# A change to a kernel

A Trainium2 kernel in Tile. Each change is traced through the code before it is run; then its result is given, and at the end why.

## The inputs

From the reference program:

~~~python
D_MODEL = 1024
BATCH = 1
SEQ = 256
DEPTH = 2
D_MIX = D_MODEL
CONV_CH = D_MIX // 4
CONV_K = 31
CONV_IN = 2 * CONV_CH
MLA_NOPE = 64
MLA_ROPE = 32
MLA_V = 64
MLA_QK = MLA_NOPE + MLA_ROPE
MLA_OUT = D_MIX // 2
MLA_HEADS = MLA_OUT // MLA_V
MLA_Q_LORA = D_MODEL // 4
MLA_KV_LORA = D_MODEL // 8
MLA_IN = MLA_Q_LORA + MLA_KV_LORA + MLA_ROPE
ROPE_THETA = 10000.0
Q_BLOCK = 128
RWKV_HEAD = 64
RWKV_CH = D_MIX - CONV_CH - MLA_OUT
RWKV_HEADS = RWKV_CH // RWKV_HEAD
DECAY_LORA = 64
ICLR_LORA = 64
GATE_LORA = 128
RWKV_IN = 3 * RWKV_CH + DECAY_LORA + ICLR_LORA + GATE_LORA
IN_COLS = CONV_IN + MLA_IN + RWKV_IN
D_FF = ((8 * D_MODEL // 3 + 127) // 128) * 128
N_EXPERTS = 8
TOP_K = 2
MOE_FF = 7 * D_MODEL // 2
MOE_BLOCK = 256
N_DENSE = (DEPTH + 1) // 2
N_MOE = DEPTH // 2
N_MOD = 6
RMS_EPS = 1e-6
LN_EPS = 1e-5
RWKV_GN_EPS = 64e-5
kernel_name = 'hybrid_parallel_group_block'
~~~

The reference program's inputs, by name, type and shape:

~~~text
x: float32 [1, 256, 1024]
c: float32 [1, 1024]
positions: int32 [1, 256]
ada_w: float32 [1024, 6144]
ada_b: float32 [6144]
ada_layer_bias: float32 [2, 6144]
norm1_g: float32 [2, 1024]
norm2_g: float32 [2, 1024]
w_in: float32 [2, 1024, 1952]
w_out: float32 [2, 1024, 1024]
conv_w: float32 [2, 31, 256]
conv_b: float32 [2, 256]
conv_ln_g: float32 [2, 256]
conv_ln_b: float32 [2, 256]
mla_q_norm_g: float32 [2, 256]
mla_w_uq: float32 [2, 256, 768]
mla_kv_norm_g: float32 [2, 128]
mla_w_ukv: float32 [2, 128, 1024]
qk_norm_q: float32 [2, 96]
qk_norm_k: float32 [2, 96]
rwkv_mu: float32 [2, 1024]
rwkv_w0: float32 [2, 256]
rwkv_w_up: float32 [2, 64, 256]
rwkv_a0: float32 [2, 256]
rwkv_a_up: float32 [2, 64, 256]
rwkv_g_up: float32 [2, 128, 256]
rwkv_k_k: float32 [2, 256]
rwkv_k_a: float32 [2, 256]
rwkv_r_k: float32 [2, 4, 64]
rwkv_ln_g: float32 [2, 256]
rwkv_ln_b: float32 [2, 256]
ffn_w_gate: float32 [1, 1024, 2816]
ffn_w_up: float32 [1, 1024, 2816]
ffn_w_down: float32 [1, 2816, 1024]
moe_router: float32 [1, 1024, 8]
moe_w_gate: float32 [1, 8, 1024, 3584]
moe_w_up: float32 [1, 8, 1024, 3584]
moe_w_down: float32 [1, 8, 3584, 1024]
~~~

## The kernel

This version passes the check below. Parts that the changes do not touch are left out, as marked.

~~~python
import math
from contextlib import ExitStack
import concourse.bass as bass
import concourse.tile as tile
from concourse import mybir
from concourse._compat import with_exitstack
F32 = mybir.dt.float32
F32R = mybir.dt.float32r
BF16 = mybir.dt.bfloat16
I32 = mybir.dt.int32
AF = mybir.ActivationFunctionType
OP = mybir.AluOpType
AX = mybir.AxisListType
PSUM = bass.MemoryType.PSUM
P = 128
T = 256
D = 1024
KD = 8
L = 2
NE = 8
FF = 2816
NFF = FF // 256
MFF = 3584
NG = MFF // 512
# ... lines 25 to 34 left out
HB = 1
# ... lines 36 to 49 left out
WSPLIT = (100, 2)
OSPL = (100, 3)
E_X = (0, 0)
E_Z = (1, 1)
E_R = (1, 0)
E_N = (1, 2)
E_P = (1, 2)
E_Q = (1, 1)
E_T = (0, 0)
E_K = (0, 0)
E_A = (1, 1)
KNOBS = dict(CONV_P=(0, 4, 8, 12, 16), CONV_V=(9, 10, 11, 12, 13, 14, 15, 16), WSPLIT=(2, 3, 4, 100), OSPL=(2, 3, 4, 100), DEPTH_H=(2, 3), ADA_P=(0, 1, 2, 3, 4, 5), AH=(1, 2), LPRE=(2, 3, 4),
             E_X=(0, 1), E_Z=(0, 1), E_R=(0, 1, 2), E_N=(0, 1, 2), E_P=(0, 1, 2), E_Q=(0, 1, 2), E_T=(0, 1), E_K=(0, 1), E_A=(0, 1))
# ... lines 63 to 69 stand in the diff
        ("lb", 48), ("n1", 8), ("n2", 8), ("qn", 2), ("kvn", 1), ("gq", 1), ("gk", 1), ("gr", 64), ("mu", 8), ("a0", 2), ("kk", 2),
        ("ka", 2), ("rk", 2)]
VO, _o = {}, 0
for _n, _w in _VEC:
    VO[_n] = (_o, _w)
    _o += _w
NV = _o
_CST = [("mA", 256), ("mcum", 129), ("lev", 160), ("id32", 32), ("hones", 2), ("ifr", 16)]
CO, _o = {}, 0
for _n, _w in _CST:
    CO[_n] = (_o, _w)
    _o += _w
NC_ = _o
# ... lines 83 to 85 left out
def trunk(ctx: ExitStack, tc: tile.TileContext, A, out, dbg=None, stop=None, soff=0):
    nc = tc.nc
    V, S, G, PE = nc.vector, nc.scalar, nc.gpsimd, nc.tensor
    cst = ctx.enter_context(tc.tile_pool(name="cst", bufs=1))
    big = ctx.enter_context(tc.tile_pool(name="big", bufs=1))
    spl = ctx.enter_context(tc.tile_pool(name="spl", bufs=3))
    sm = ctx.enter_context(tc.tile_pool(name="sm", bufs=2))
    dr = ctx.enter_context(tc.tile_pool(name="dr", bufs=1, space=bass.MemoryType.DRAM))
    ring = ctx.enter_context(tc.tile_pool(name="ring", bufs=RING))
    ps = ctx.enter_context(tc.tile_pool(name="ps", bufs=1, space=PSUM))
    PB = {"mm": 2, "at": 2, "r0": 1, "r1": 1, "pt": 1, "cv": 1}
    FREE4 = ("r0", "r1", "pt", "cv")
    rot = [0]
    def bank(tag, shape, name):
        if tag is None:
            tag = FREE4[rot[0] % 4]
            rot[0] += 1
        return ps.tile(shape, F32, tag=tag, name=name, bufs=PB[tag])
# ... lines 104 to 108 left out
    def wtile(src, n):
        pool, m = rings.pop(0)
        rings.append((pool, m))
        w = pool.tile([P, 2048], F32, tag="w", name="w", bufs=m)
# ... lines 113 to 116 left out
    def drop_ring(pool):
        rings[:] = [r for r in rings if r[0] is not pool]
    def phase_pool(name):
        return tc.tile_pool(name=name, bufs=1, side="right", reuse_waits="tile")
    ccol = cst.tile([P, KD], F32, name="ccol")
    nc.scalar.dma_start(ccol, A["c"])
    x = big.tile([P, 2, D], F32, tag="x", name="x")
# ... lines 124 to 133 left out
    def load_consts():
        cs = big.tile([P, D], F32, tag="cs", name="cs")
        hold.append(cs)
# ... lines 137 to 178 left out
    for l in range(L):
# ... lines 180 to 182 left out
        G.tensor_scalar(g32[:, l], vc(l, "n1", 0, 16), math.sqrt(D), None, OP.mult)
# ... lines 184 to 186 left out
    S.activation(silu, ccol, AF.Tanh, scale=0.5)
    V.tensor_scalar(silu, silu, 0.5, 0.5, OP.mult, OP.add)
    V.tensor_tensor(cpad[:, :, 0], silu, ccol, OP.mult)
    def cond_tiles(ws, tag):
# ... lines 191 to 197 left out
        S.copy(rows[:, :n * P], pb[:, :n * P])
# ... lines 199 to 206 left out
    def ada_rest(pool, a, b):
        for j in range(a, b, 2):
            ws = []
            for i in range(2):
                w = pool.tile([P, D], F32, tag="adw", name="adw", bufs=ADA_B)
                nc.sync.dma_start(w, A["ada"][j + i])
                ws.append(w)
# ... lines 214 to 220 left out
    def gates(l, a):
        pb = bank("pt", [P, 512], "pgate")
        PE.transpose(pb[0:8, 0:P], mod[:, l, a:a + 8], ident)
        g_ = sm.tile([P, T], F32, tag="F", name="g8")[0:8, 0:P]
        S.copy(g_, pb[0:8, 0:P])
        nc.gpsimd.dma_start(grows[l][a // 24], g_)
    def gate_row(l, a, tag):
        t_ = big.tile([P, D], F32, tag=tag, name="g" + tag)
        nc.gpsimd.dma_start(t_, grows[l][a // 24].rearrange("a b -> (a b)").unsqueeze(0).to_broadcast([P, D]))
# ... lines 230 to 233 left out
    def rope_tables():
# ... lines 235 to 255 left out
        for lim, op, dd in ((math.pi, OP.is_gt, -2 * math.pi), (-math.pi, OP.is_lt, 2 * math.pi)):
# ... lines 257 to 265 left out
    def splitw(src, n=1024, shape=None, eng=None, pool=None):
        wh = (pool or spl).tile([P, 1024], F32R, tag="wh", name="wh", bufs=3 if pool in (None, spl) else MSPL)
        wl = wls[0].tile([P, 1024], F32R, tag="wl", name="wl", bufs=wls[1])
        h = wh[:, :n]
        lo = wl[:, :n]
        if shape is not None:
            h = h.rearrange("p (a b) -> p a b", a=shape[0])
            lo = lo.rearrange("p (a b) -> p a b", a=shape[0])
        S.copy(h, src)
        if eng is G and GH > 1:
            a = shape[0] if shape else n
            for i in range(GH):
                c_ = slice(i * a // GH, (i + 1) * a // GH)
# ... lines 279 to 283 left out
        PE.matmul(o, aH, bH, start=start, stop=False)
        PE.matmul(o, aH, bL, start=False, stop=False)
        PE.matmul(o, aL, bH, start=False, stop=stop)
    def squares(xn, ss, t, hf):
        c_ = slice(hf * 512, (hf + 1) * 512)
        S.activation(xn[:, t, c_], x[:, t, c_], AF.Square, accum_out=ss[:, t, hf:hf + 1])
    def norm_front(xn, ss):
        rs = sm.tile([P, 2], F32, tag="rs", name="rs")
        for t in range(2):
            V.tensor_scalar(rs[:, t:t + 1], ss[:, t, 0:1], ss[:, t, 1:2], D * RMS_EPS, OP.add, OP.add)
# ... lines 294 to 296 left out
        for kp in range(4):
            pt = bank(FREE4[kp], [P, 2, T], "pxT")
            for t in range(2):
                for kk in range(2):
                    k = 2 * kp + kk
                    PE.transpose(pt[:, kk, t * P:(t + 1) * P], xn[:, t, k * P:(k + 1) * P], ident)
            xT.append(pt)
        return xT
    def modulate(out_, in_, l, a, k, act=None):
        g, sh = mod[:, l, a + 8 + k:a + 9 + k], mod[:, l, a + k:a + k + 1]
        if k % 2 if act is None else act:
# ... lines 308 to 310 left out
    def norm_k(xT, l, a, k, hH, hL, act=None):
        F = sm.tile([P, T], F32, tag="F", name="F")
        modulate(F, xT[k // 2][:, k % 2], l, a, k, act)
        S.copy(hH[:, k], F)
        V.tensor_tensor(hL[:, k], F, hH[:, k].bitcast(F32), OP.subtract)
    def new_xn():
        return big.tile([P, 2, D], F32, tag="xn", name="xn"), sm.tile([P, 2, 2], F32, tag="ss", name="ss")
# ... lines 318 to 331 left out
    def rproj(l, xT, hH, hL, mx):
        puR = [bank(tg, [P, 2, T], "puR") for tg in ("mm", "mm", "at", "at")]
        wr = None
        if l == 0:
            w2 = mx.tile([P, 4, D], F32, tag="MT", name="w2")
        def stage(k):
            ws = []
            for j in (k, 8 + k):
# ... lines 340 to 342 left out
                elif i < 6:
                    tg = ("smA", "cs")[i - 4]
                    w = big.tile([P, D], F32, tag=tg, name=tg)
                else:
                    w = mx.tile([P, D], F32, tag="adw", name="adw", bufs=ADA_B)
                nc.sync.dma_start(w, A["ada"][j])
                ws.append(w)
            pc = cond_tiles(ws, None)
            V.tensor_tensor(mod[:, 0, k:k + 1], pc[:, 0:1], bias[:, 0, k:k + 1], OP.add)
            V.tensor_scalar(mod[:, 0, 8 + k:9 + k], pc[:, 1:2], bias[:, 0, 8 + k:9 + k], g32[:, 0, k:k + 1], OP.add, OP.mult)
            V.tensor_copy(cond[:, k:k + 1], pc[:, 0:1])
            V.tensor_copy(cond[:, 8 + k:9 + k], pc[:, 1:2])
        if l:
            for k in range(KD):
                norm_k(xT, l, 0, k, hH, hL)
            for i in range(4):
                wr = wtile(A["winR"][l, i], 2048)
                for k4 in range(2):
                    WH, WL = splitw(wr[:, k4 * D:(k4 + 1) * D], eng=G if 2 * i + k4 < LPRE else wsel(WSPLIT[l]))
                    for k in range(4 * k4, 4 * k4 + 4):
                        for h in range(2):
                            c_ = slice((k % 4) * 256 + h * P, (k % 4) * 256 + (h + 1) * P)
# ... lines 365 to 370 left out
        for i, tg in enumerate(("gate", "cB")):
            t_ = big.tile([P, 2, 2, T], F32, tag=tg, name="xS")
            for q in range(2):
                (S.copy, V.tensor_copy)[q](t_[:, q], xT[2 * i + q])
                xS.append(t_[:, q])
        stage(0)
        for k in range(KD):
# ... lines 378 to 382 left out
            WH, WL = splitw(wr[:, (k % 2) * D:(k % 2 + 1) * D])
            for i in range(8):
                o = puR[i // 2][:, i % 2]
                c_ = slice(i * P, (i + 1) * P)
# ... lines 387 to 392 left out
    def mixers(l, hH, hL, puR, mx):
# ... lines 394 to 396 left out
        def cp_(e, v=False):
            return V.tensor_copy if e[l] == 1 or e[l] == 0 and v else S.copy
        def rbank(shape, name):
            rr[0] += 1
            return bank(("r0", "r1")[rr[0] % 2], shape, name)
        def thread_r():
            smA = big.tile([P, D], F32, tag="smA", name="smA")
# ... lines 404 to 440 left out
            psS = bank("cv", [P, 512], "psS")
# ... lines 442 to 449 left out
            S.copy(rsx, rs.unsqueeze(2).to_broadcast([P, 8, 64]))
# ... lines 451 to 462 left out
            for j in range(2):
                pc = rbank([P, 2, 129], "pc")
                for c in range(2):
                    PE.matmul(pc[:, c], th1[:, c, j * P:(j + 1) * P], C("mcum"), start=True, stop=True)
                S.activation(Ep[:, j], pc, AF.Exp)
                S.activation(En[:, j], pc, AF.Exp, scale=-1.0)
# ... lines 469 to 514 left out
            psB = bank("cv", [P, 512], "psB")
# ... lines 516 to 520 left out
            S.copy(bsum, psB[:, :8])
# ... lines 522 to 540 left out
            for c in range(2):
                for h in range(4):
                    j, s = divmod(h, 2)
                    hc = c * 4 + h
                    r0 = 64 * s
                    pa = rbank([P, 4, P], "pA")
                    arhs = AR[r0:r0 + 64, j, c].rearrange("p a t -> p (a t)")
                    PE.matmul(pa[:, 0:2].rearrange("p a t -> p (a t)"), bt[r0:r0 + 64, j, c * P:(c + 1) * P], arhs, start=True, stop=True)
                    PE.matmul(pa[:, 2:4].rearrange("p a t -> p (a t)"), kt[r0:r0 + 64, j, c * P:(c + 1) * P], arhs, start=True, stop=True)
# ... lines 550 to 554 left out
            hss = [slice(c * 4, c * 4 + 4) for c in range(2)]
            rt = ("r0", "r1")
            q32 = [slice(32 * i, 32 * i + 32) for i in range(4)]
            NTl, Rr, Tt, Xx = [], [], [], []
            for c in range(2):
# ... lines 560 to 572 left out
                Xx.append(mx.tile([P, 4, 64], F32, tag=f"X{c}", name="X")[:, :, 0:32])
# ... lines 574 to 639 left out
            pS = bank("r0", [P, 2, 64], "pS")
            for h in range(4):
                j, s = divmod(h, 2)
                r = slice(64 * s, 64 * s + 64)
                PE.matmul(pS[r, j], bktok[:, 1, h * 64:(h + 1) * 64], vtok[:, 0, h * 64:(h + 1) * 64], start=True, stop=False)
                PE.matmul(pS[r, j], bktok[:, 0, h * 64:(h + 1) * 64], WU[0][:, 1, h], start=False, stop=True)
            for j in range(2):
                for s in range(2):
                    r = slice(64 * s, 64 * s + 64)
# ... lines 649 to 657 left out
            for c in range(2):
# ... lines 659 to 669 left out
                V.tensor_reduce(st[:, 0:4], py, AX.X, OP.add)
# ... lines 671 to 675 left out
                V.tensor_reduce(st[:, 4:8], ysq, AX.X, OP.add)
# ... lines 677 to 684 left out
        def thread_m():
# ... lines 686 to 696 left out
            pst = bank("pt", [P, 512], "pst")
# ... lines 698 to 714 left out
            S.copy(krT[0:32], pu[0:32, 1])
            kr0 = mx.tile([P, 2, 32], F32, tag="kr0", name="kr0")
            pst = bank("pt", [P, 512], "pst")
            for t in range(2):
                PE.transpose(pst[:, 32 + 32 * t:64 + 32 * t], krT[0:32, t * P:(t + 1) * P], ident[0:32, 0:32])
            S.copy(kr0, pst[:, 32:96].rearrange("p (t d) -> p t d", t=2))
# ... lines 721 to 735 left out
            r1 = r12[:, 0]
# ... lines 737 to 745 left out
            rope(krr[:, 0:1], kr0[:, 0:1], tb[:, 1, 0], 1, r1[:, 0:1], r2[:, 0:1])
            rope(krr[:, 1:2], kr0[:, 1:2], tb[:, 1, 1], 1, r1[:, 0:1], r2[:, 0:1])
# ... lines 748 to 752 left out
            for t in range(2):
                for hf in range(2):
                    pq = bank("at", [P, 512], "pq")
# ... lines 756 to 759 left out
                    pk = bank("at", [P, 512], "pk")
# ... lines 761 to 765 left out
                V.tensor_reduce(s8[:, 0, t], j1, AX.X, OP.add)
                rope(q[:, t, :, 64:96], q[:, t, :, 64:96], tb[:, 0, t], 8, r1, r2)
# ... lines 768 to 770 left out
                V.tensor_reduce(s8[:, 1, t], j2, AX.X, OP.add)
# ... lines 772 to 780 left out
            def head_a(h):
                if h % 4 == 0:
                    kf = mx.tile([P, 2, 4, 96], F32, tag="kf", name="kf")
                    qk["kf"] = kf
                    for t in range(2):
                        r_ = s8[:, 1, t, h:h + 4]
                        (G if E_K[l] else V).tensor_tensor(kf[:, t, :, 0:64], kv[:, t, h:h + 4, 0:64], r_.unsqueeze(2).to_broadcast([P, 4, 64]), OP.mult)
                        (G if E_K[l] else V).tensor_tensor(kf[:, t, :, 64:96], krr[:, t:t + 1].to_broadcast([P, 4, 32]), r_.unsqueeze(2).to_broadcast([P, 4, 32]), OP.mult)
                qkT = qkTs[h % 2]
                pt = bank("mm", [P, 2, T], "ptq")
                for i, (src, hh) in enumerate(((q, h), (qk["kf"], h % 4))):
                    for t in range(2):
                        PE.transpose(pt[:96, i, t * P:(t + 1) * P], src[:, t, hh], ident)
                S.activation(qkT[:96, 0], pt[:96, 0], AF.Copy, scale=gq[:96, l, 0:1])
                (V.tensor_scalar(qkT[:96, 1], pt[:96, 1], gq[:96, l, 1:2], None, OP.mult) if E_Q[l] == 1 or E_Q[l] == 0 and h % 2 else
                 S.activation(qkT[:96, 1], pt[:96, 1], AF.Copy, scale=gq[:96, l, 1:2]))
                psc = bank("at", [P, 512], "psc")
# ... lines 798 to 801 left out
                mxx = sm.tile([P, 4], F32, tag="mxx", name="mxx", bufs=4)
                V.tensor_reduce(mxx[:, 0:1], psc[:, 0:128], AX.X, OP.max)
                V.tensor_reduce(mxx[:, 1:2], psc[:, 128:384], AX.X, OP.max)
                V.scalar_tensor_tensor(mxx[:, 0:2], mxx[:, 0:2], -1.0, s8[:, 0, :, h], OP.mult, OP.mult)
                pe = mx.tile([P, 384], F32, tag="pe", name="pe", bufs=DEPTH_H[l])
# ... lines 807 to 810 left out
            def head_b(h, psc, pe, mxx):
                ppt = bank(("pt", "cv")[h % 2], [P, 4, P], "ppt")
# ... lines 813 to 824 left out
            for h in range(8):
                hq.append((h, *head_a(h)))
                yield
                if len(hq) == DEPTH_H[l]:
                    head_b(*hq.pop(0))
# ... lines 830 to 835 left out
        def thread_c():
# ... lines 837 to 843 left out
            S.copy(ca, pua)
# ... lines 845 to 856 left out
            pcv = bank("cv", [P, 2, T], "pcv") if npe else None
# ... lines 858 to 885 left out
            pm = bank("cv", [P, 512], "pm")
# ... lines 887 to 892 left out
            pvv = bank("cv", [P, 512], "pvv")
# ... lines 894 to 899 left out
            pm2 = bank("cv", [P, 512], "pm2")
# ... lines 901 to 913 left out
        def drive(threads):
            p0 = tc.cur_priority
            live = [[g, a, float(n), 0, p0 + b] for g, a, n, b in threads]
            while live:
# ... lines 918 to 930 left out
        S.copy(mixH[:, 0:2], yc)
        V.tensor_tensor(mixL[:, 0:2], yc, mixH[:, 0:2].bitcast(F32), OP.subtract)
        dump(f"yc{l}", yc)
        for j2 in range(2):
            pt = bank(("cv", "pt")[j2], [P, 2, T], "ptm")
            for jj in range(2):
                for t in range(2):
                    PE.transpose(pt[:, jj, t * P:(t + 1) * P], ot[:, t, (2 * j2 + jj) * P:(2 * j2 + jj + 1) * P], ident)
            S.copy(mixH[:, 2 + 2 * j2:4 + 2 * j2], pt)
            V.tensor_tensor(mixL[:, 2 + 2 * j2:4 + 2 * j2], pt, mixH[:, 2 + 2 * j2:4 + 2 * j2].bitcast(F32), OP.subtract)
        for c in range(2):
            pt = bank(("r0", "r1")[c], [P, 2, P], "ptr")
            c_ = slice(c * P, (c + 1) * P)
            for j in range(2):
                PE.transpose(pt[:, j], yt[:, c, j * P:(j + 1) * P], ident)
            S.copy(mixH[:, 6:8, c_], pt)
            V.tensor_tensor(mixL[:, 6:8, c_], pt, mixH[:, 6:8, c_].bitcast(F32), OP.subtract)
        return mixH, mixL
    def gated_add(acc, gb, sq, ts=(0, 1)):
        xn, ss = sq
        for t in ts:
            for hf in range(2):
                cs_ = slice(hf * 512, (hf + 1) * 512)
                tmp = xn[:, t, cs_]
                V.tensor_tensor(tmp, acc[t][hf], gb[:, cs_], OP.mult)
                V.tensor_tensor(x[:, t, cs_], x[:, t, cs_], tmp, OP.add)
                squares(xn, ss, t, hf)
    def accs():
        return [[bank(tg, [P, 512], "acc") for _ in range(2)] for tg in ("mm", "at")]
    def outproj(l, mixH, mixL, gb, sq):
# ... lines 961 to 963 left out
        def mm(k, t, WH, WL):
            ts_ = slice(t * P, (t + 1) * P)
            for hf in range(2):
                cs_ = slice(hf * 512, (hf + 1) * 512)
                mm3(acc[t][hf], mixH[:, k, ts_], mixL[:, k, ts_], WH[:, cs_], WL[:, cs_], k == 0, k == KD - 1)
        last = []
        for k in range(KD):
            if k % 2 == 0:
                w = wt[k // 2]
            W = splitw(w[:, (k % 2) * D:(k % 2 + 1) * D], eng=wsel(OSPL[l]))
# ... lines 974 to 976 left out
            else:
                last.append(W)
        for t in range(2):
            for i in range(3):
                mm(5 + i, t, *last[i])
            gated_add(acc, gb, sq, (t,))
    def dense_ffn(hH, hL, fp, sq):
        acc = accs()
        pend = None
        def down(p, last, ts=(0, 1), W=None):
            f, H, Lo, wd, kk = p
            WH, WL = W or splitw(wd[:, kk * D:(kk + 1) * D])
            for t in ts:
                ts_ = slice(t * P, (t + 1) * P)
                for hf in range(2):
                    cs_ = slice(hf * 512, (hf + 1) * 512)
                    mm3(acc[t][hf], H[:, ts_], Lo[:, ts_], WH[:, cs_], WL[:, cs_], f == 0, last)
        for i in range(NFF):
# ... lines 995 to 997 left out
            if i == NFF - 3:
                gates(0, 40)
                gb = gate_row(0, 40, "smA")
# ... lines 1001 to 1004 left out
            for kk in range(2):
# ... lines 1006 to 1011 left out
                sgt = fp.tile([P, T], F32, tag="sgt", name="sgt", bufs=2)
                S.activation(sgt, pgu[:, 0], AF.Silu)
                V.tensor_tensor(sgt, sgt, pgu[:, 1], OP.mult)
                H = fp.tile([P, T], F32R, tag="h1H", name="h1H", bufs=2)
                Lo = fp.tile([P, T], F32R, tag="h1L", name="h1L", bufs=2)
                S.copy(H, sgt)
                V.tensor_tensor(Lo, sgt, H.bitcast(F32), OP.subtract)
                if pend is not None and f < 2 * NFF - 1:
                    down(pend, False)
                    pend = None
                pend = [pend, (f, H, Lo, wd, kk)] if pend else (f, H, Lo, wd, kk)
        W = [splitw(p[3][:, p[4] * D:(p[4] + 1) * D]) for p in pend]
        for t in range(2):
            for i in range(2):
                down(pend[i], i == 1, (t,), W[i])
            gated_add(acc, gb, sq, (t,))
    rg = cst.tile([P, KD, NE], F32, name="rg")
    shr = cst.tile([P, NE], F32, name="shr")
    def router_gain():
        V.tensor_tensor(rg, router, mod[:, 1, 24:32].unsqueeze(2).to_broadcast([P, KD, NE]), OP.mult)
        V.tensor_reduce(shr, rg.rearrange("p k e -> p e k"), AX.X, OP.add)
        pb = bank("pt", [P, 512], "pshr")
# ... lines 1034 to 1036 left out
    def logits(xn, ss):
        xF = big.tile([P, 2, KD, P], F32, tag="hH", name="xF")
        pl = bank("mm", [P, 512], "pl")
        for t in range(2):
            for k4 in range(2):
                k_ = slice(4 * k4, 4 * k4 + 4)
                pt = bank(FREE4[2 * t + k4], [P, 4, P], "pxT")
                for kk in range(4):
                    k = 4 * k4 + kk
                    PE.transpose(pt[:, kk], x[:, t, k * P:(k + 1) * P], ident)
                if k4:
                    S.copy(xF[:, t, k_], pt)
                else:
                    V.tensor_copy(xF[:, t, k_], pt)
# ... lines 1051 to 1053 left out
        V.scalar_tensor_tensor(rs, ss[:, :, 0], D * RMS_EPS, ss[:, :, 1], OP.add, OP.add)
# ... lines 1055 to 1057 left out
        po = bank("at", [P, 512], "plt")
# ... lines 1059 to 1063 left out
    def moe(xn, gb, mp, pl, rs):
        mA = C("mA").rearrange("p (f t) -> p f t", f=2)
        csm = mp.tile([P, NCM], F32, tag="csm", name="csm")
        nc.scalar.dma_start(csm, A["csm"])
        iota = csm[:, 0:P]
        pr = mp.tile([P, 2, NE], F32, tag="pr", name="pr")
        lm = mp.tile([P, 2, 2], F32, tag="lm", name="lm")
        for t in range(2):
            V.scalar_tensor_tensor(pr[:, t], pl[:, t * NE:(t + 1) * NE], rs[:, t:t + 1], shr, OP.mult, OP.add)
        V.tensor_reduce(lm[:, :, 0], pr, AX.X, OP.max)
        V.tensor_tensor(pr, pr, lm[:, :, 0:1].to_broadcast([P, 2, NE]), OP.subtract)
        S.activation(pr, pr, AF.Exp)
        dm = mp.tile([P, 1], F32, tag="dm", name="dm")
        S.activation(dm, pr[:, 0, 0:1], AF.Silu)
        a = mp.tile([P, 2, NE, NE], F32, tag="ra", name="ra")
        b = mp.tile([P, 2, NE, NE], F32, tag="rb", name="rb")
        mlo = csm[:, 128:256].rearrange("p (t e f) -> p t e f", t=2, e=NE)
        sel = mp.tile([P, 2, NE], F32, tag="sel", name="sel")
# ... lines 1082 to 1084 left out
        V.tensor_reduce(sel, a, AX.X, OP.add)
        V.tensor_scalar(sel, sel, 1.5, None, OP.is_lt)
        pp = bank("cv", [P, 512], "pp")
# ... lines 1088 to 1090 left out
        slot = mp.tile([P, 2, NE], F32, tag="slot", name="slot")
        V.tensor_scalar(slot, sel, -1000.0, 1000.0 + soff, OP.mult, OP.add)
        V.tensor_tensor(slot, slot, pp[:, 0:2 * NE].rearrange("p (t e) -> p t e", t=2), OP.add)
        dump("slot", slot)
        wgt = mp.tile([P, 2, NE], F32, tag="wgt", name="wgt")
        V.tensor_tensor(wgt, pr, sel, OP.mult)
        V.tensor_reduce(lm[:, :, 1], wgt, AX.X, OP.add)
        V.reciprocal(lm[:, :, 1], lm[:, :, 1])
        V.tensor_tensor(wgt, wgt, lm[:, :, 1:2].to_broadcast([P, 2, NE]), OP.mult)
        dump("wgt", wgt)
        npre = len(rings)
        pn = bank("cv", [P, 512], "pn")
        for t in range(2):
            PE.matmul(pn[:, 0:NE], ones, sel[:, t], start=(t == 0), stop=(t == 1))
        cmx = mp.tile([P, NE + 1], F32, tag="cmx", name="cmx")
        V.tensor_copy(cmx[:, 0:NE], pn[:, 0:NE])
        V.tensor_reduce(cmx[:, NE:], pn[:, 0:NE], AX.X, OP.max)
        am = mp.tile([P, 16], F32, tag="am", name="am")
        ami = mp.tile([P, 2], I32, tag="ami", name="ami")
# ... lines 1110 to 1117 stand in the diff
        which = nc.values_load(ami[0:1, 0:1], min_val=0, max_val=len(ARMS))
        tc.switch_hint({e: which for e in mybir.ALL_ENGINES}, len(ARMS) + 1, label="moe")
        x32 = [mp.tile([P, 4, P], F32, tag=f"x32{i}", name="x32") for i in range(2)]
        xHL = [(t[:, 0], t[:, 1]) for t in (big.tile([P, 2, KD, P], F32R, tag="hH", name="xHL"),)]
        xHL.append(tuple(big.tile([P, KD, P], F32R, tag=t, name=n) for t, n in (("smA", "xH"), ("gate", "xL"))))
        ohTs = [mp.tile([P, 2, P], F32R, tag=f"ohT{i}", name="ohT") for i in range(3)]
        sws = [mp.tile([P, 1], F32, tag=f"sw{i}", name="sw") for i in range(3)]
        def positions():
            sq3 = [P, NE, NE]
            a3, b3, perm = a[:, 0], a[:, 1], b[:, 0]
            rk = mp.tile([P, NE], F32, tag="rk", name="rk")
            V.tensor_scalar(cmx[:, 0:1], cmx[:, 0:1], 1000.0, None, OP.add)
            c3 = cmx[:, 0:NE]
            V.tensor_tensor(a3, c3.unsqueeze(1).to_broadcast(sq3), c3.unsqueeze(2).to_broadcast(sq3), OP.subtract)
            V.scalar_tensor_tensor(b3, a3, 0.0, mlo[:, 0], OP.is_equal, OP.mult)
            V.scalar_tensor_tensor(a3, a3, 0.0, b3, OP.is_gt, OP.add)
            V.tensor_reduce(rk, a3, AX.X, OP.add)
            V.tensor_tensor(perm, rk.unsqueeze(1).to_broadcast(sq3), csm[:, 0:NE].unsqueeze(2).to_broadcast(sq3), OP.is_equal)
            slotP = mp.tile([P, 2, NE], F32, tag="slotP", name="slotP")
            wgtP = mp.tile([P, 2, NE], F32, tag="wgtP", name="wgtP")
            co = mp.tile([P, NE], F32, tag="co", name="co")
            coi = mp.tile([P, NE], I32, tag="coi", name="coi")
            for o, i in ((co, csm[:, 0:NE]), (slotP[:, 0], slot[:, 0]), (slotP[:, 1], slot[:, 1]), (wgtP[:, 0], wgt[:, 0]), (wgtP[:, 1], wgt[:, 1])):
                V.tensor_tensor(a3, perm, i.unsqueeze(1).to_broadcast(sq3), OP.mult)
                V.tensor_reduce(o, a3, AX.X, OP.add)
# ... lines 1143 to 1157 stand in the diff
                    xt = big.tile([P, KD, P], F32, tag="hL", name="xt")
                    tmp = [xt[:, k] for k in range(KD)]
                else:
                    tmp = [x32[k // 4][:, k % 4] for k in range(KD)]
                pgs = []
            xH, xL = xHL[j % 2]
            for k4 in range(2):
                if n > 64:
                    pg = bank("cv" if r else ("r0", "r1")[k4], [P, 4, P], "pgth")
                    pgs += [pg[:, kk] for kk in range(4)]
                for k in range(4 * k4, 4 * k4 + 4):
                    for t in range(2):
                        PE.matmul(pgs[k], xn[:, t, k * P:(k + 1) * P], oh[:, t, 0:n], start=(t == 0), stop=(t == 1))
                for k in range(4 * k4, 4 * k4 + 4):
                    modulate(tmp[k], pgs[k], 1, 24, k, k4)
                if n > 64:
                    k_ = slice(4 * k4, 4 * k4 + 4)
                    src = xt[:, k_] if r else x32[k4]
# ... lines 1176 to 1187 stand in the diff
                        PE.matmul(po[r_, 256:257], w_[:, t], wgt[:, t, r:r + 1], start=(t == 0), stop=(t == 1))
                V.tensor_copy(ohTs[i], po[:, 0:256].rearrange("p (t s) -> p t s", t=2))
                V.tensor_copy(sws[i], po[:, 256:257])
            return got
        def overflow(fp):
            for e in range(NE):
                s2 = fp.tile([P, 2], F32, tag="s2", name="s2")
                oh = fp.tile([P, 2, P], F32, tag="oh2", name="oh2")
                for t in range(2):
                    V.tensor_scalar(s2[:, t:t + 1], slot[:, t, e:e + 1], -float(P), None, OP.add)
                    V.tensor_scalar(oh[:, t], iota, s2[:, t:t + 1], None, OP.is_equal)
                xg = big.tile([P, KD, P], F32, tag="hL", name="xg")
                for k in range(KD):
                    pg = bank("cv", [P, 512], "pg2")
                    for t in range(2):
                        PE.matmul(pg[:, :P], xn[:, t, k * P:(k + 1) * P], oh[:, t], start=(t == 0), stop=(t == 1))
                    modulate(xg[:, k], pg[:, :P], 1, 24, k)
                ohT = fp.tile([P, 2, P], F32, tag="ohT2", name="ohT2")
                for t in range(2):
                    V.tensor_scalar(oh[:, t], oh[:, t], wgt[:, t, e:e + 1], None, OP.mult)
                po = bank("cv", [P, 512], "po2")
                for t in range(2):
                    PE.transpose(po[:, t * P:(t + 1) * P], oh[:, t], ident)
                V.tensor_copy(ohT, po[:, 0:256].rearrange("p (t s) -> p t s", t=2))
                y = [bank(t_, [P, 512], "y2") for t_ in ("r0", "r1")]
                for g in range(NG):
                    pgu = [bank("mm", [P, 512], "pG2"), bank("at", [P, 512], "pU2")]
                    for pp_, nm in zip(pgu, ("mg", "mu")):
                        for k2 in range(4):
                            w = fp.tile([P, 1024], F32, tag="fw", name="fw", bufs=2)
# ... lines 1218 to 1221 left out
                    h1 = fp.tile([P, 512], F32, tag="h12", name="h12")
                    S.activation(h1, pgu[0], AF.Silu)
                    V.tensor_tensor(h1, h1, pgu[1], OP.mult)
                    pt = bank("cv", [P, 4, P], "pth2")
                    for i in range(4):
                        PE.transpose(pt[:, i], h1[:, i * P:(i + 1) * P], ident)
                    hT = fp.tile([P, 4, P], F32, tag="hT2", name="hT2")
                    V.tensor_copy(hT, pt)
                    for i in range(4):
                        w = fp.tile([P, 1024], F32, tag="fw", name="fw", bufs=2)
                        nc.sync.dma_start(w, A["md"][e, g, i // 2, :, (i % 2) * D:(i % 2 + 1) * D])
                        for hf in range(2):
                            PE.matmul(y[hf], hT[:, i], w[:, hf * 512:(hf + 1) * 512],
                                      start=(g == 0 and i == 0), stop=(g == NG - 1 and i == 3))
                for hf in range(2):
                    cs_ = slice(hf * 512, (hf + 1) * 512)
                    yy = fp.tile([P, 512], F32, tag="yy2", name="yy")
                    V.tensor_tensor(yy, y[hf], gb[:, cs_], OP.mult)
                    for t in range(2):
                        pc = bank("mm", [P, 512], "pc2")
                        PE.matmul(pc, ohT[:, t], yy, start=True, stop=True)
                        V.tensor_tensor(x[:, t, cs_], x[:, t, cs_], pc, OP.add)
        def order_of(e):
            o = []
            for g in range(NG):
                o += [("mg", e, g, 0), ("mu", e, g, 0), ("mg", e, g, 1), ("mu", e, g, 1)]
                if g:
                    o += [("md", e, g - 1, 0), ("md", e, g - 1, 1)]
            return o + [("md", e, NG - 1, 0), ("md", e, NG - 1, 1)]
        slots = []
        for pool, m in rings:
            slots.append(pool.tile([P, 2048], F32, tag="w", name="w", bufs=m))
        turn = [0]
        def load(key, parts=False):
            w, (nm, e, g, hf) = slots[turn[0] % npre], key
            src = A[nm][at[e], g, hf] if e else A[nm][0, g, hf]
            if e:
                src = src.rearrange("o p c -> (o p) c")
            turn[0] += 1
            if parts:
                for i in range(2):
                    nc.sync.dma_start(*(a.rearrange("p (a h c) -> p h a c", a=2, h=2)[:, i] for a in (w, src)))
            else:
                nc.sync.dma_start(w, src)
            return w
# ... lines 1267 to 1273 stand in the diff
        spare = big.tile([P, 2, 512], F32, tag="cs", name="spare")
# ... lines 1275 to 1300 stand in the diff
                assert got[0] == key[0] and got[2:] == key[1:]
                if pre:
                    key, w = pre.pop(0)
                    assert got == key
                    return w
                return load(got, j == NE - 1 and not keys)
            def gateup(g):
                h1 = spare[:, (j * NG + g) % 2]
                if small:
                    pG = bank("mm", [P, 512], "pGU")
                    for hf in range(2):
                        w = [nextw(nm, g, hf) for nm in ("mg", "mu")]
# ... lines 1313 to 1319 stand in the diff
                pG = bank("mm", [P, 512], "pG")
                pU = bank("at", [P, 512], "pU")
                for hf in range(2):
                    for pp_, nm in ((pG, "mg"), (pU, "mu")):
                        w = nextw(nm, g, hf)
                        for q2 in range(2):
                            WH, WL = msplit(w[:, q2 * 1024:(q2 + 1) * 1024])
                            for kk in range(2):
                                k = hf * 4 + q2 * 2 + kk
                                cs_ = slice(kk * 512, (kk + 1) * 512)
                                mm3(pp_, xH[:, k], xL[:, k], WH[:, cs_], WL[:, cs_], k == 0, k == KD - 1)
                S.activation(h1, pG, AF.Silu)
                V.tensor_tensor(h1, h1, pU, OP.mult)
                return h1
            ys = []
            def down(g, h1):
                wds = [nextw("md", g, hf) for hf in range(2)]
# ... lines 1337 to 1344 stand in the diff
                    if g == 0:
                        ys.append(bank(("r0", "r1")[j % 2], [P, 512], "y"))
                    for i in range(4):
                        for hf in range(2):
                            o = (i % 2) * D + hf * 512
                            PE.matmul(ys[0][64 * hf:64 * hf + 64], H[:, i], wds[i // 2][:, o:o + 512], start=g == 0 and i == 0, stop=g == NG - 1 and i == 3)
                    return
                H = mp.tile([P, 4, P], F32R, tag="mH", name="mH", bufs=HB)
                Lo = mp.tile([P, 4, P], F32R, tag="mL", name="mL", bufs=HB)
                S.copy(H, pt)
                V.tensor_tensor(Lo, pt, H.bitcast(F32), OP.subtract)
                if g == 0:
                    ys.extend(bank(t_, [P, 512], "y") for t_ in ("r0", "r1"))
                def mm(i, hf, WH, WL):
                    mm3(ys[hf], H[:, i], Lo[:, i], WH, WL, g == 0 and i == 0, g == NG - 1 and i == 3)
                last = j == NE - 1 and g == NG - 1
                for i in range(2 if last else 4):
                    WH, WL = msplit(wds[i // 2][:, (i % 2) * D:(i % 2 + 1) * D])
                    for hf in range(2):
                        cs_ = slice(hf * 512, (hf + 1) * 512)
                        mm(i, hf, WH[:, cs_], WL[:, cs_])
                if last:
                    for hf in range(2):
                        WH, WL = msplit(wds[1].rearrange("p (a h c) -> p h a c", a=2, h=2)[:, hf], (2, 512))
                        for i in range(2):
                            mm(2 + i, hf, WH[:, i], WL[:, i])
            pend = None
            for g in range(NG):
                h1 = gateup(g)
                if g == 0 and done:
                    done()
                if pend:
# ... lines 1377 to 1391 stand in the diff
                for hf in range(2):
                    yH, yL = yHL[:, 0, hf], yHL[:, 1, hf]
                    V.scalar_tensor_tensor(ys[hf], ys[hf], sw, gb[:, hf * 512:(hf + 1) * 512], OP.mult, OP.mult)
                    S.copy(yH, ys[hf])
                    V.tensor_tensor(yL, ys[hf], yH.bitcast(F32), OP.subtract)
            def combine():
                for hf in range(2):
                    cs_ = slice(hf * 512, (hf + 1) * 512)
# ... lines 1400 to 1415 stand in the diff
        for hf in range(2):
            squares(*sq, t, hf)
    for l in range(L):
        with ExitStack() as st:
            if l:
                early = ctx.enter_context(phase_pool("early"))
                add_ring(early, EARLY)
            wls[1] = WLB[l]
            wls[0] = st.enter_context(phase_pool(f"wl{l}"))
            with phase_pool(f"mx{l}") as mx:
                xT = norm_front(*sq)
                hH, hL = new_h()
                puR = rproj(l, xT, hH, hL, mx)
# ... lines 1429 to 1432 left out
            gb = gate_row(l, 16, "gate")
            sq = new_xn()
            outproj(l, mixH, mixL, gb, sq)
# ... lines 1436 to 1455 left out
def _consts():
    import numpy as np
# ... lines 1458 to 1474 left out
def _consts_moe():
    import numpy as np
# ... lines 1477 to 1480 left out
def _causal():
    import numpy as np
    p = np.arange(P)
    return np.where(p[None, :] <= p[:, None], 0.0, -1e30).astype(np.float32)
def _pack(i):
    import numpy as np
# ... lines 1487 to 1491 left out
    d["x"] = ac(i["x"].reshape(T, D))
    d["c"] = ac(cm(i["c"].reshape(-1)))
    d["pos"] = ac(cm(i["positions"].reshape(-1)))
    d["ada"] = ac(i["ada_w"].reshape(KD, P, 48, P).transpose(2, 1, 0, 3).reshape(48, P, D))
# ... lines 1496 to 1507 left out
    for l in range(L):
# ... lines 1509 to 1529 left out
        winR.append(np.stack([a.reshape(P, 2048) for a in r]) if l else np.concatenate(r, 2).reshape(P, 4, 2048).transpose(1, 0, 2))
        tiles = [w[:, :, 512:768], w[:, :, 0:256], w[:, :, 256:512]]
        win.append(np.stack([t.reshape(P, 2048) for t in tiles]))
        win2.append(w[:, :, 768:928].reshape(P, 1280))
        a = np.zeros((P, D), np.float32)
# ... lines 1535 to 1539 left out
        smA.append(a)
        put("gr", np.broadcast_to(np.concatenate([i["qk_norm_q"][l][64:], i["qk_norm_k"][l][64:]]), (P, 64)))
        smB.append(i["mla_w_uq"][l].reshape(2, P, 768).transpose(1, 0, 2).reshape(P, 1536))
        smC.append(i["mla_w_ukv"][l])
        wout.append(i["w_out"][l].reshape(4, 2, P, D).transpose(0, 2, 1, 3).reshape(4, P, 2048))
# ... lines 1545 to 1550 left out
    d["fd"] = ac(i["ffn_w_down"][0].reshape(NFF, 2, P, D).transpose(0, 2, 1, 3).reshape(NFF, P, 2048))
    d["router"] = ac(i["moe_router"][0].reshape(KD, P, NE).transpose(1, 0, 2))
    for n, s in (("mg", "moe_w_gate"), ("mu", "moe_w_up")):
        d[n] = ac(i[s][0].reshape(NE, 2, 4, P, NG, 512).transpose(0, 4, 1, 3, 2, 5).reshape(NE, NG, 2, P, 2048))
    d["md"] = ac(i["moe_w_down"][0].reshape(NE, NG, 2, 2, P, D).transpose(0, 1, 2, 4, 3, 5).reshape(NE, NG, 2, P, 2048))
    return d
def kernel(**inputs):
    import concourse.bacc as _bacc
    from concourse.bass_utils import run_bass_kernel_spmd as _run
    arrays = _pack(inputs)
    nc = _bacc.Bacc("TRN2", target_bir_lowering=False, num_devices=1)
    args = {n: nc.dram_tensor(n, a.shape, mybir.dt.from_np(a.dtype), kind="ExternalInput").ap() for n, a in arrays.items()}
    out = nc.dram_tensor("out", (T, D), F32, kind="ExternalOutput").ap()
# ... lines 1564 to 1566 left out
    return r.results[0]["out"].reshape(1, T, D)
~~~

## The check

Each version is built for the chip and then run in the instruction-level simulator with its race detector on. The run must end, and the outputs must be finite and agree with the reference within bounds. A version can fail by a data race, a semaphore race, a deadlock, NaN or inf, wrong values, a read of memory that it has not written, or a refusal by the build. The simulator fills memory that was never written with NaN and refuses most reads of bytes that still belong to an earlier tile. Tile gives a tile its slot at its first write; tiles of one tag take their slots in the order in which the code first writes them, while other ready work may be reordered; a deadlock over slots is found when the kernel is built. The race detector takes semaphore waits and drains, with what follows from them, as order. Queue order serves between TensorE's matmuls and transposes, except in the row-tile case below; on another engine it does not order a compute instruction's write after an earlier compute instruction's read, whatever the distance. It also counts as data races, when nothing orders them, two engines on one PSUM bank and 32-partition quadrant, reads included; two matmuls from different row tiles of one tiling mode into one bank and quadrant; and two Pool instructions in which different Q7 cores both read or both write the same 16 partitions, the cores being counted from each operand's start partition. A wait on an engine's compute instruction covers its earlier compute instructions. Most reads of SBUF or PSUM bytes last written under another tensor's name are refused, padding included.

## Change 1, to the kernel above

~~~diff
--- before.py
+++ after.py
@@ -63,7 +63,23 @@
 KL = dict(ADA_P=(0,), AH=(0,), LPRE=(1,))
 SCHED = (((4, 1.2, 0), (16, 3, 1000), (16, 3, 20000), (14, 1.5, 0)), ((0, 1.2, 10000), (10, 0.8, 20000), (0, 1.2, 300), (12, 1.0, 10000)))
 LARGE = (2, 3, 4, 7)
-ARMS = [(t0, k) for t0 in range(2) for k in LARGE]
+ARMS = [(t0, k, m) for t0 in range(2) for k in LARGE for m in range(3 if k < 7 else 1)]
+def _order(t0, k, m):
+    import itertools
+    need = {2: 1.22, 1: 0.89, 0: 0.46}
+    kinds = [2] * k + [0] * m
+    kinds += [1] * (NE - 1 - len(kinds))
+    best = None
+    for seq in sorted(set(itertools.permutations(kinds))):
+        lead, t = 0.27, 0.0
+        for kd in (1 + t0,) + seq:
+            t += max(need[kd], 1.0 - lead)
+            lead = min(max(lead + need[kd] - 1.0, 0.0), 0.27)
+        c = (round(t, 6), lead)
+        if best is None or c < best[0]:
+            best = c, seq
+    pools = {2: list(range(1, k + 1)), 1: list(range(k + 1, NE - m)), 0: list(range(NE - m, NE))}
+    return [(0, 1 + t0)] + [(pools[kd].pop(0), kd) for kd in best[1]]
 DEC = math.exp(-0.5)
 MID = 63
 _VEC = [("cw", 62), ("cb", 2), ("clg", 2), ("clb", 2),
@@ -1110,8 +1126,16 @@
         V.tensor_scalar(am[:, 0:NE], cmx[:, 0:NE], 64.0, None, OP.is_gt)
         V.tensor_reduce(am[:, 8:9], am[:, 1:NE], AX.X, OP.add)
         V.tensor_scalar(am[:, 9:12], csm[:, LARGE[0]:LARGE[0] + 3], am[:, 8:9], None, OP.is_lt)
-        V.tensor_scalar(am[:, 12:13], am[:, 0:1], float(len(LARGE)), None, OP.mult)
+        V.tensor_scalar(am[:, 9:12], am[:, 9:12], 3.0, None, OP.mult)
+        V.tensor_scalar(am[:, 12:13], am[:, 0:1], float(len(ARMS) // 2), None, OP.mult)
+        few = mp.tile([P, 12], F32, tag="few", name="few")
+        V.tensor_scalar(few[:, 0:NE], cmx[:, 0:NE], 32.0, None, OP.is_le)
+        V.tensor_reduce(few[:, 8:9], few[:, 1:NE], AX.X, OP.add)
+        V.tensor_scalar(few[:, 8:9], few[:, 8:9], 2.0, None, OP.min)
+        V.tensor_scalar(few[:, 9:10], am[:, 8:9], float(LARGE[2]) + 0.5, None, OP.is_lt)
+        V.tensor_tensor(few[:, 10:11], few[:, 8:9], few[:, 9:10], OP.mult)
         V.tensor_reduce(am[:, 13:14], am[:, 9:13], AX.X, OP.add)
+        V.tensor_tensor(am[:, 13:14], am[:, 13:14], few[:, 10:11], OP.add)
         V.tensor_scalar(am[:, 14:15], cmx[:, NE:], float(P - soff), float(len(ARMS)), OP.is_gt, OP.mult)
         V.tensor_tensor(am[:, 15:16], am[:, 13:14], am[:, 14:15], OP.max)
         V.tensor_copy(ami[:, 0:1], am[:, 15:16])
@@ -1143,15 +1167,15 @@
             V.tensor_copy(coi, co)
             return slotP, wgtP, coi
         def gather(r, j, kinds, slot, wgt):
-            n = P if True in kinds else 64
+            n = 32 << max(kinds)
             oh = mp.tile([P, 2, P], F32, tag="oh", name="oh")
             for t in range(2):
                 V.tensor_scalar(oh[:, t, 0:n], iota[:, 0:n], slot[:, t, r:r + 1], None, OP.is_equal)
             o = 64 * (j % 2)
-            small = [x32[k // 4][:, k % 4, o:o + 64] for k in range(KD)]
-            if n == 64:
+            small = [x32[k // 4][:, k % 4, o:o + min(n, 64)] for k in range(KD)]
+            if n <= 64:
                 tmp = small
-                pg = bank("cv", [P, KD, 64], "pgth")
+                pg = bank("cv", [P, KD, n], "pgth")
                 pgs = [pg[:, k] for k in range(KD)]
             else:
                 if r:
@@ -1176,12 +1200,14 @@
                     S.copy(xH[:, k_], src)
                     V.tensor_tensor(xL[:, k_], src, xH[:, k_].bitcast(F32), OP.subtract)
             got = {}
-            for big_ in kinds:
-                i = 2 if big_ and len(kinds) > 1 else j % 2
-                got[big_] = small, xH, xL, ohTs[i], sws[i]
+            for kd in kinds:
+                i = 2 if kd == 2 and len(kinds) > 1 else j % 2
+                got[kd] = small, xH, xL, ohTs[i], sws[i]
                 po = bank("cv", [P, 512], "poh")
-                for r_ in ((slice(0, P),) if big_ else (slice(0, 64), slice(64, P))):
-                    w_ = oh[:, :, 0:P if big_ else 64]
+                m = 32 << kd
+                for r0 in range(0, P, m):
+                    r_ = slice(r0, r0 + m)
+                    w_ = oh[:, :, 0:m]
                     for t in range(2):
                         PE.matmul(po[r_, t * P:(t + 1) * P], w_[:, t], ident, start=True, stop=True)
                     for t in range(2):
@@ -1267,7 +1293,7 @@
         at = {}
         first = order_of(0)
         pre = [(key, load(key)) for key in first[:npre]]
-        gth = gather(0, 0, (False, True), slot, wgt)
+        gth = gather(0, 0, (1, 2), slot, wgt)
         slotP, wgtP, coi = positions()
         for r in range(1, NE):
             at[r] = bass.ds(nc.values_load(coi[0:1, r:r + 1], engines=[mybir.EngineType.SP], min_val=0, max_val=NE - 1), 1)
@@ -1275,26 +1301,22 @@
         turn0 = turn[0]
         for arm in tc.Switch(which, len(ARMS) + 1, hint="moe"):
             turn[0] = turn0
-            t0, k = ARMS[min(arm, len(ARMS) - 1)]
             if arm == len(ARMS):
                 with tc.tile_pool(name="ovf", bufs=1) as fp:
                     overflow(fp)
-            order, many, few = [0], list(range(1, k + 1)), list(range(k + 1, NE))
-            prev = bool(t0)
-            while many or few:
-                prev = bool(many) and (not prev or not few)
-                order.append((many if prev else few).pop(0))
+            order = _order(*ARMS[min(arm, len(ARMS) - 1)])
             with tc.tile_pool(name=f"mp{arm}", bufs=1) as mp2:
                 wls[:] = mp2, MWL
-                experts(mp2, gb, order, [r <= k if r else bool(t0) for r in order], spare, gth, lambda r, j, big_: gather(r, j, (big_,), slotP, wgtP)[big_], order_of, load, list(pre))
-    def experts(mp, gb, order, larges, spare, gth, gather, order_of, load, pre):
+                experts(mp2, gb, order, spare, gth, lambda r, j, kd: gather(r, j, (kd,), slotP, wgtP)[kd], order_of, load, list(pre))
+    def experts(mp, gb, order, spare, gth, gather, order_of, load, pre):
         def msplit(src, shape=None):
             mc[0] += 1
             return splitw(src, 1024, shape, V, mp if mc[0] % (3 + MSPL) >= 3 else spl)
         mc = [0]
-        def expert(j, small, cur, done):
+        def expert(j, kind, cur, done):
+            small = kind < 2
             x32, xH, xL, ohT, sw = cur
-            keys = order_of(order[j])
+            keys = order_of(order[j][0])
             nxt = None
             def nextw(*key):
                 got = keys.pop(0)
@@ -1313,7 +1335,16 @@
                         for q in range(4):
                             k = hf * 4 + q
                             for i in range(2):
-                                PE.matmul(pG[64 * i:64 * i + 64], x32[k], w[i][:, q * 512:(q + 1) * 512], start=k == 0, stop=k == KD - 1)
+                                if kind:
+                                    PE.matmul(pG[64 * i:64 * i + 64], x32[k], w[i][:, q * 512:(q + 1) * 512], start=k == 0, stop=k == KD - 1)
+                                else:
+                                    for a in range(2):
+                                        r0 = 64 * i + 32 * a
+                                        PE.matmul(pG[r0:r0 + 32, 0:256], x32[k], w[i][:, q * 512 + a * 256:q * 512 + (a + 1) * 256], start=k == 0, stop=k == KD - 1)
+                    if not kind:
+                        S.activation(h1[64:128, 0:256], pG[0:64, 0:256], AF.Silu)
+                        V.tensor_tensor(h1[64:128, 0:256], h1[64:128, 0:256], pG[64:128, 0:256], OP.mult)
+                        return h1
                     S.activation(h1[64:128], pG[0:64], AF.Silu)
                     V.tensor_tensor(h1[64:128], h1[64:128], pG[64:128], OP.mult)
                     return h1
@@ -1337,8 +1368,18 @@
                 pt = bank("pt", [P, 4, P], "pth")
                 n = 64 if small else P
                 r_ = slice(P - n, P)
-                for i in range(4):
+                for i in range(4 if kind else 2):
                     PE.transpose(pt[:, i, 0:n], h1[r_, i * P:(i + 1) * P], ident[r_, r_])
+                if kind == 0:
+                    H = mp.tile([P, 4, 64], F32, tag="mS", name="mS", bufs=2)
+                    S.copy(H[:, 0:2], pt[:, 0:2, 0:64])
+                    if g == 0:
+                        ys.append(bank(("r0", "r1")[j % 2], [P, 512], "y"))
+                    for i in range(4):
+                        for q in range(4):
+                            o = (i % 2) * D + q * 256
+                            PE.matmul(ys[0][32 * q:32 * q + 32, 0:256], H[:, i % 2, 32 * (i // 2):32 * (i // 2) + 32], wds[i // 2][:, o:o + 256], start=g == 0 and i == 0, stop=g == NG - 1 and i == 3)
+                    return
                 if small:
                     H = mp.tile([P, 4, 64], F32, tag="mS", name="mS", bufs=2)
                     S.copy(H, pt[:, :, 0:64])
@@ -1377,15 +1418,16 @@
                     down(*pend)
                 pend = (g, h1)
             if j + 1 < NE:
-                nxt = gather(order[j + 1], j + 1, larges[j + 1])
+                nxt = gather(order[j + 1][0], j + 1, order[j + 1][1])
             down(*pend)
             yHL = big.tile([P, 2, 2, 512], F32R, tag="hL", name="yHL")
             if small:
-                yH, yL = yHL[:, 0, 0], yHL[:, 1, 0]
-                y = ys[0]
-                for hf in range(2):
-                    r_ = slice(64 * hf, 64 * hf + 64)
-                    V.scalar_tensor_tensor(y[r_], y[r_], sw[r_], gb[r_, hf * 512:(hf + 1) * 512], OP.mult, OP.mult)
+                n, m = (64, 512) if kind else (32, 256)
+                yH, yL = yHL[:, 0, 0, 0:m], yHL[:, 1, 0, 0:m]
+                y = ys[0][:, 0:m]
+                for q in range(P // n):
+                    r_ = slice(n * q, n * q + n)
+                    V.scalar_tensor_tensor(y[r_], y[r_], sw[r_], gb[r_, q * m:(q + 1) * m], OP.mult, OP.mult)
                 S.copy(yH, y)
                 V.tensor_tensor(yL, y, yH.bitcast(F32), OP.subtract)
             else:
@@ -1400,16 +1442,23 @@
                     r_, i = (slice(64 * hf, 64 * hf + 64), 0) if small else (slice(0, P), hf)
                     for t in range(2):
                         pc = bank("at", [P, 512], "pcmb")
-                        PE.matmul(pc, ohT[r_, t], yHL[r_, 0, i], start=True, stop=False)
-                        PE.matmul(pc, ohT[r_, t], yHL[r_, 1, i], start=False, stop=True)
+                        if kind:
+                            PE.matmul(pc, ohT[r_, t], yHL[r_, 0, i], start=True, stop=False)
+                            PE.matmul(pc, ohT[r_, t], yHL[r_, 1, i], start=False, stop=True)
+                        else:
+                            for q in range(2):
+                                r_ = slice(64 * hf + 32 * q, 64 * hf + 32 * q + 32)
+                                o_ = pc[:, q * 256:(q + 1) * 256]
+                                PE.matmul(o_, ohT[r_, t], yHL[r_, 0, 0, 0:256], start=q == 0, stop=False)
+                                PE.matmul(o_, ohT[r_, t], yHL[r_, 1, 0, 0:256], start=False, stop=q == 1)
                         V.tensor_tensor(x[:, t, cs_], x[:, t, cs_], pc, OP.add)
                         if j == NE - 1:
                             nc.sync.dma_start(out[t * P:(t + 1) * P, cs_], x[:, t, cs_])
             return nxt, combine
-        cur = gth[larges[0]]
+        cur = gth[order[0][1]]
         done = None
         for j in range(NE):
-            cur, done = expert(j, not larges[j], cur, done)
+            cur, done = expert(j, order[j][1], cur, done)
         done()
     sq = new_xn()
     for t in range(2):
~~~

### Trace

1. Hunks in order.
- `ARMS` gains `m`; `_order` builds (expert, kind) lists on the host.
- Arm index: new tile `few`; `am[:, 9:14]` rescaled.
- `gather`: `n = 32 << max(kinds)`, `pg` is [P, 8, n] in "cv", `small` slices `x32`.
- `ohT`/`sw`: `po` ("cv") written in `m`-partition pieces.
- First gather with kinds (1, 2); switch over `len(ARMS) + 1` arms.
- `expert`: `small = kind < 2`.
- `gateup` kind 0: `pG` ("mm") in four quadrants; `h1[64:128, 0:256]`.
- `down` kind 0: two transposes into `pt`, `H`, `ys[0]` in four quadrants.
- Epilogue: `y`, `sw`, `gb` in 32-row pieces.
- `combine` kind 0: four matmuls into `pc` ("at").
- Driver loop reads `order[j][1]`.

2. Arm index. Per `t0`: k = 2, 3, 4 with three `m` each, and k = 7 with one, so 10 entries and `len(ARMS) = 20`. The index is 10·t0 + 3·idx(k) + m. `csm[:, 2:5]` is read as iota 2, 3, 4, and `is_lt` against the count of large experts c gives idx 0 for c ≤ 2, 1 for c = 3, 2 for c = 4, 3 for c ≥ 5. Times 3: 0, 3, 6, 9. `few[:, 10]` is min(count ≤ 32, 2) when c < 4.5, else 0. The maximum is 19, overflow is 20, and `max_val=len(ARMS)` covers it. `few[:, 0:8]`, 8, 9 and 10 are each written before they are read; column 11 is untouched.

3. `_order`. For (1, 4, 2): kinds are four 2s, two 0s, one 1; pools are 2:[1..4], 1:[5], 0:[6, 7]. For k = 7, m = 0: pool 2 is [1..7], the others are empty, and the sizes match. Ranks sort by descending count, with expert 0 pinned by +1000, so ranks 8−m..7 are the smallest, and at least m of them hold ≤ 32 tokens. The index logic agrees with the table.

4. Do kind-0 arms exist in the program? `for arm in tc.Switch(...)` traces all 21 arms, so 12 arms with m ≥ 1 are built. At run time 512 assignments fall on 8 experts, mean 64; whether one of experts 1..7 gets ≤ 32 depends on the data. The path was plainly added for such a case, but the inputs are not printed.

5. `gather`, kind 0. n = 32; `oh[:, t, 0:32]` is written and only 0:32 is read. `pg` is 8·32·4 = 1024 bytes, one bank; groups k = 0..7 open and close in turn (`start=(t == 0)`, `stop=(t == 1)`). `tmp[k]` is `x32[..][:, k % 4, o:o+32]`, o = 0 or 64, matching the [P, 32] source. For `po`, r0 = 0, 32, 64, 96 with lhsT `oh[:, t, 0:32]` (K = 128, M = 32): four column tiles, each writing columns 0:128, 128:256 and then 256:257 as a closed two-matmul group. All 128 partitions of `po[:, 0:257]` are written before the two copies. Kinds (1, 2) reproduce the old (False, True) case, including i = 2.

6. `gateup`, kind 0. r0 = 0, 32 (gate, a = 0, 1) and 64, 96 (up). Four groups are open at once in one bank, each with `start=k == 0`. The Trainium skill, "PSUM — Partial Sum Buffer", says a first matmul clears bits only on the quadrants it writes and that groups in different quadrants of one bank are independent. Each group owns its quadrant, and all have K = 128, so there is a single row tile. Silu of `pG[0:64, 0:256]` lands in `h1[64:128, 0:256]` and multiplies `pG[64:128, 0:256]`: row 64+32a+s meets up half a, slot s. The VectorE op has one PSUM input and waits on the activation through `h1`.

7. `down`, kind 0. n = 64; i = 0, 1 transposes `h1[64:128, i*128:(i+1)*128]`, inside the written columns 0:256. `pt[p, i, 32a+s]` holds ff index a·256 + i·128 + p. `H[:, 0:2]` copies only those. Matmul i uses `H[:, i % 2, 32*(i//2):+32]`, ff chunk 2·(i//2) + i%2 = i, against `wds[i // 2]` at `(i % 2) * D`, also chunk i. For i = 3, q = 3: o = 1024 + 768 = 1792, ending at 2048. Output quadrant q holds columns q·256..; one group per quadrant, started at g = 0, i = 0. Values line up.

8. Epilogue. q = 0..3 scales `y[32q:32q+32]` by `sw` and `gb[r_, 256q:256q+256]`; the SBUF operands share a start partition. `yHL[:, 0/1, 0, 0:256]` is written on 128 partitions, which is exactly what `combine` reads.

9. `combine`, kind 0, accumulation. hf = 0: q = 0 uses `r_` = 0:32 into `pc[:, 0:256]`, q = 1 uses 32:64 into `pc[:, 256:512]`. hf = 1 uses 64:96 and 96:128. Only the first matmul has `start`; it writes 128 partitions and clears the bank's bits, so q = 1's first matmul overwrites and its second adds. That is the first-matmul-only idiom on disjoint columns, and the sums are right if the writes do not collide.

10. `combine`, kind 0, row tiles. Are the q = 0 and q = 1 matmuls ordered? `ohT[r_, t]` and `yHL[r_, ...]` start at partitions 0 and 32 with K = 32. The Trainium skill, "TensorE: Matmul & The Clock Gate", says the row position follows the operands' start partition and that small-K matmuls in distinct row groups run concurrently. So these are row tiles (0, 0) and (32, 0) of the same mode, K = 32, M = 128. Both write the single tile `pc = bank("at", [P, 512], "pcmb")`, one 2 KiB bank, on all four quadrants. The second matmul of q = 0 and the first of q = 1 are neighbours on TensorE, with no other engine's instruction between them and disjoint columns. Nothing printed puts a wait there; queue order is all there is, and the check excludes it across row tiles. In the old small path one `pc` sees only one `r_`, and the next `r_` gets a fresh `pc`. Here two row tiles share a bank and quadrant on every (hf, t) of every kind-0 expert, which the check counts as a data race whatever the timing.

11. Build concerns. `few` adds 64 bytes a partition (48 padded to a multiple of 32). PSUM tags and bank counts are unchanged. Row position 96 is among the listed positions 0/32/64/96. On any limit for 21 switch arms or for program size the Trainium skill does not say. The reassigned `r_` is rebuilt per q and per hf, so it leaves no stale slice.

12. Weighing. Indices, written ranges and accumulation flags all close (steps 2 to 9). The one fault is step 10, certain on every schedule once a kind-0 expert's `combine` runs, and first met at hf = 0, t = 0. A pass requires that the data select an arm with m = 0, or that the builder add a wait that is not printed. A build-time refusal of the same pair remains possible but is not shown. The forecast is a PSUM bank race between row tiles in `pc`.

Verdict before the run: it fails with a data race (chance of passing: 22 in 100).

### Result

The version failed with a data race.

~~~text
PsumBankConflict: PSUM bank conflict (core 0): PE WRITE(pcmb_31718) and the earlier PE WRITE(pcmb_31718) both use PSUM bank 7, partitions 0-31, and nothing orders them: the earlier instruction is PE instruction #5472 and engine PE is only synchronized with PE instructions through #5445. PSUM collision: two Tensor Engine matmuls from different row tiles (stationary operands at SBUF partitions 0 and 32, tiling mode 32x128) write the same PSUM bank quadrant (partitions 0-127 and 0-127) without ordering. The PE array runs different row tiles of one tiling mode concurrently; on trn2 this is NRT error 1004 (PSUM_COLLISION) at 4 or more fp32 columns per matmul and silently wrong sums at 1-2 columns.
Prior Instruction I-31720 :  PE Matmult out=[dt.float32@pcmb_31718_set:[[512, 128], [1, 256]]] in=[dt.float32r@yHL_31623_set+1024:[[2048, 32], [1, 256]], dt.float32r@ohT_6759_set:[[256, 32], [1, 128]]] start_tensor_calc=False stop_tensor_calc=False tile_size=(32, 128) tile_position=(0, 0)  update:S[PE_49]++1
Current Instruction I-31721 :  PE Matmult out=[dt.float32@pcmb_31718_set+256:[[512, 128], [1, 256]]] in=[dt.float32r@yHL_31623_set+65536:[[2048, 32], [1, 256]], dt.float32r@ohT_6759_set+8192:[[256, 32], [1, 128]]] start_tensor_calc=False stop_tensor_calc=False tile_size=(32, 128) tile_position=(32, 0)  update:S[PE_49]++1
~~~

## Trying a fix

Step 10 found this fault: I-31720 is the second matmul of `q` = 0 at partition 0, I-31721 the first of `q` = 1 at partition 32, both writing `pcmb_31718` in bank 7. Each row tile needs its own PSUM tile.

~~~diff
--- before.py
+++ after.py
@@ -1442,15 +1442,18 @@
                     r_, i = (slice(64 * hf, 64 * hf + 64), 0) if small else (slice(0, P), hf)
                     for t in range(2):
-                        pc = bank("at", [P, 512], "pcmb")
                         if kind:
+                            pc = bank("at", [P, 512], "pcmb")
                             PE.matmul(pc, ohT[r_, t], yHL[r_, 0, i], start=True, stop=False)
                             PE.matmul(pc, ohT[r_, t], yHL[r_, 1, i], start=False, stop=True)
+                            V.tensor_tensor(x[:, t, cs_], x[:, t, cs_], pc, OP.add)
                         else:
                             for q in range(2):
                                 r_ = slice(64 * hf + 32 * q, 64 * hf + 32 * q + 32)
-                                o_ = pc[:, q * 256:(q + 1) * 256]
-                                PE.matmul(o_, ohT[r_, t], yHL[r_, 0, 0, 0:256], start=q == 0, stop=False)
-                                PE.matmul(o_, ohT[r_, t], yHL[r_, 1, 0, 0:256], start=False, stop=q == 1)
-                        V.tensor_tensor(x[:, t, cs_], x[:, t, cs_], pc, OP.add)
+                                c_ = slice(hf * 512 + q * 256, hf * 512 + (q + 1) * 256)
+                                pc = bank("at", [P, 512], "pcmb")
+                                o_ = pc[:, 0:256]
+                                PE.matmul(o_, ohT[r_, t], yHL[r_, 0, 0, 0:256], start=True, stop=False)
+                                PE.matmul(o_, ohT[r_, t], yHL[r_, 1, 0, 0:256], start=False, stop=True)
+                                V.tensor_tensor(x[:, t, c_], x[:, t, c_], o_, OP.add)
                         if j == NE - 1:
                             nc.sync.dma_start(out[t * P:(t + 1) * P, cs_], x[:, t, cs_])
~~~

Each `q` now writes its own `pcmb` tile, and a slot of tag "at" is rewritten only after the vector add that read it, so row tiles meet in no bank without order. Eight tiles instead of four rotate through two slots, each read before the next but one, so no slot deadlock is expected. The columns of `x` are covered once each. The remaining risk is a later fault in the kind-0 path that the race hid. Chance of passing: 88 in 100.

The patched version passed the check.

The run confirms that the patched version ends without a race and agrees with the reference; it was not run on a chip. The patch cures the fault: each `q` writes its own tile, so no two row tiles meet in one bank without a wait. It keeps the kind-0 path and gives up only the shared bank, taking two vector adds of 256 columns where one of 512 stood. No other printed line needs the same mending.

## Why change 1 failed

The rule is on the PSUM page that step 6 names: different row tiles of one tiling mode may not write one bank and quadrant unsynchronised. The check does not count queue order as order between them. That page measures an error from 4 fp32 columns per matmul; these write 256, so a chip is exposed too (not run). The old small path was safe because each `pc` saw one `r_`, and its slot was rewritten only after the VectorE add had read it.

The trace in hindsight. Step 10 decided it, naming the exact pair; step 9 rightly held the accumulation flags sound apart from the collision. Step 2 read `csm[:, 2:5]` as 2, 3, 4, which rests on the printed name in `iota = csm[:, 0:P]`; the body of `_consts_moe` is left out. The failing run settles three doubts: the data select an arm with m ≥ 1 (step 4), the build accepts 21 arms (step 11), and the builder adds no wait between the pair (step 12). The patched version passed, so the race hid no second fault that the check finds.

To carry over. When a change slices matmul operands into 32- or 64-partition pieces, list for each PSUM tile the operand start partitions of every matmul that writes it; two different starts of one tiling mode into one bank and quadrant collide even on disjoint columns, unless a wait or an explicit drain separates them or each gets its own tile.
